# A change to a kernel

A Trainium2 kernel in raw Bass. Each change is traced through the code before it is run; then its result is given, and at the end why.

## The inputs

From the reference program:

~~~python
D_MODEL = 1024
BATCH = 1
SEQ = 1024
DEPTH = 1
CHUNK = 64
HEAD_DIM = 64
RWKV_WIDTH = D_MODEL // 2
RWKV_HEADS = RWKV_WIDTH // HEAD_DIM
ATTN_WIDTH = D_MODEL - RWKV_WIDTH
ATTN_HEADS = ATTN_WIDTH // HEAD_DIM
KV_HEADS = 2
GQA_GROUP = ATTN_HEADS // KV_HEADS
KV_WIDTH = KV_HEADS * HEAD_DIM
WINDOW = 128
WINDOW_CHUNKS = WINDOW // CHUNK
DECAY_LORA = 64
AAA_LORA = 64
GATE_LORA = 128
D_FF = -(-8 * D_MODEL // (3 * 256)) * 256
NORM_EPS = 1e-6
GN_EPS = 64e-5
L2_EPS = 1e-12
NEG_INF = -1e30
RWKV_IN_WIDTH = 3 * RWKV_WIDTH + DECAY_LORA + AAA_LORA + GATE_LORA
IN_WIDTH = RWKV_IN_WIDTH + ATTN_WIDTH + 2 * KV_WIDTH
kernel_name = "hybrid_rwkv7_swa_sink_alibi_block"
_drawn_inputs = setup_inputs
def setup_inputs(seed: int = 0) -> dict:
    key = jax.random.key(seed)
    ks = jax.random.split(key, 24)
    nrm = lambda k, shape, s: jax.random.normal(k, shape, jnp.float32) * s
    L = DEPTH
    return {
        "x": nrm(ks[0], (BATCH, SEQ, D_MODEL), 1.0),
        "norm_mix_g": 1.0 + nrm(ks[1], (L, D_MODEL), 0.02),
        "w_in": nrm(ks[2], (L, D_MODEL, IN_WIDTH), D_MODEL ** -0.5),
        "mu_shift": jax.random.uniform(ks[3], (L, RWKV_IN_WIDTH), jnp.float32),
        "w0": nrm(ks[4], (L, RWKV_WIDTH), 0.5),
        "w_up": nrm(ks[5], (L, DECAY_LORA, RWKV_WIDTH), DECAY_LORA ** -0.5),
        "a0": nrm(ks[6], (L, RWKV_WIDTH), 0.5),
        "a_up": nrm(ks[7], (L, AAA_LORA, RWKV_WIDTH), AAA_LORA ** -0.5),
        "g_up": nrm(ks[8], (L, GATE_LORA, RWKV_WIDTH), GATE_LORA ** -0.5),
        "k_k": 0.85 + nrm(ks[9], (L, RWKV_WIDTH), 0.05),
        "k_a": 1.0 + nrm(ks[10], (L, RWKV_WIDTH), 0.05),
        "r_k": nrm(ks[11], (L, RWKV_HEADS, HEAD_DIM), 0.1),
        "gn_g": 1.0 + nrm(ks[12], (L, RWKV_WIDTH), 0.02),
        "gn_b": nrm(ks[13], (L, RWKV_WIDTH), 0.02),
        "sinks": nrm(ks[14], (L, ATTN_HEADS), 1.0),
        "w_out": nrm(ks[15], (L, D_MODEL, D_MODEL), D_MODEL ** -0.5),
        "norm_ffn_g": 1.0 + nrm(ks[16], (L, D_MODEL), 0.02),
        "w_gate_up": nrm(ks[17], (L, D_MODEL, 2 * D_FF), D_MODEL ** -0.5),
        "w_down": nrm(ks[18], (L, D_FF, D_MODEL), D_FF ** -0.5),
        "norm_final_g": 1.0 + nrm(ks[19], (D_MODEL,), 0.02),
    }
def setup_inputs(seed=0):
    import zlib
    import numpy as np
    out = dict(_drawn_inputs(seed))
    spreads = {}
    factors = {'norm_mix_g': 3.053,
     'k_k': 36.311,
     'gn_g': 21.847,
     'gn_b': 21.98,
     'sinks': 25.272,
     'norm_ffn_g': 4.128,
     'norm_final_g': 8.056}
    for name, (base, spread) in spreads.items():
        noise = np.random.default_rng([zlib.crc32(name.encode()), seed]).standard_normal(out[name].shape)
        drawn = base * np.exp(spread * noise) if base else spread * noise
        out[name] = __import__('jax').numpy.asarray(drawn.astype(out[name].dtype))
    for name, factor in factors.items():
        out[name] = (out[name] * factor).astype(out[name].dtype)
    return out
~~~

## The kernel

This version passes the check below. Parts that the changes do not touch are left out, as marked.

~~~python
from contextlib import ExitStack
import numpy as np
import concourse.bass as bass
from concourse import mybir
ALU = mybir.AluOpType
ACT = mybir.ActivationFunctionType
AX_X = mybir.AxisListType.X
F32 = mybir.dt.float32
F32R = mybir.dt.float32r
U32 = mybir.dt.uint32
P = 128
T = 1024
D = 1024
NT = T // P
KD = D // P
# ... lines 16 to 22 left out
FF = 2816
HALF = 512
KF = FF // P // 2
CHUNKS = [(0, 4), (4, 8), (8, KF)]
# ... lines 27 to 63 left out
def hybrid_block(nc, x_t, par_in, w_in, w0, w_up, a_up, g_up, sinks, w_out, w_gate_up, w_down, norm_final_g,
                 consts, bias_in, out):
    root = ExitStack()
    def sem(name):
        return root.enter_context(nc.semaphore(name))
    BASE = (nc.sbuf_base + 31) // 32 * 32
    K = 1024
    def at(name, kb, shape, dt=F32):
        return nc.alloc_sbuf_tensor_at(name, shape, dt, offset=BASE + int(kb * K))
# ... lines 73 to 76 left out
    hb_dram = nc.dram_tensor("hid_scratch", (8, KF, P, HALF), F32, kind="Internal").ap()
    ws_dram = nc.dram_tensor("down_sums", (KD // 2, 4, P, KF * P), F32, kind="Internal").ap()
    d_i = nc.dram_tensor("inv_scratch", (2 * 64 * (16 * P + 16),), F32, kind="Internal").ap()
    with root:
        bank = [root.enter_context(nc.psum_tensor(f"bank{b}", [P, HALF], F32)) for b in range(8)]
        full = [sem(f"bank_full{b}") for b in range(8)]
        free = [sem(f"bank_free{b}") for b in range(8)]
        class Jobs:
# ... lines 85 to 108 left out
            def claim(self, pe, job, t):
                b = self.bank_of[job]
                pe.wait_ge(free[b], self.before(job, t))
                return bank[b]
            def done(self, mm, job):
                mm.then_inc(full[self.bank_of[job]], 1)
            def result(self, eng, job, t):
                b = self.bank_of[job]
                eng.wait_ge(full[b], self.before(job, t) + 1)
                return bank[b]
# ... lines 119 to 174 left out
        tm = at("tm", 112, [P, 2, HALF])
        vo = at("vo", 149.5, [P, W])
        st8 = at("st8", 148.5, [P, 10, H])
        snk = at("snk", 151.75, [P, H])
        mix = at("mix", 152, [P, 8, T])
        prod = at("prod", 184, [P, 2, HALF])
        sb = [at("scores0", 88, [P, H, BAND]), at("scores1", 197, [P, H, BAND]), at("scores2", 102, [P, H, BAND])]
        rnx = at("rnx", 116, [P, 2, 4, 2, HD])
        sgt0, einv0, ecs0 = at("sgt0", 197, [P, W]), at("einv0", 149.5, [P, NP, P]), small[:, 44:48]
        gT = vT
        KB = at("KB", 88, [P, H, 2, P])
        NB = [at("NB0", 128, [P, H, 2, P]), at("NB1", 96, [P, H, 2, P])]
        Ts1, Ts2 = at("Ts1", 104, [P, H, P]), at("Ts2", 108, [P, H, P])
        X, XT = at("X", 112, [P, H, P]), at("XT", 116, [P, H, P])
        ein, einv = at("ein", 120, [P, NP, P + 1]), at("einv", 123, [P, NP, P])
        bt, kt_, rs_, us_ = (at(n, kb, [P, W]) for n, kb in (("bt", 126), ("kt", 136), ("rs", 138), ("us", 140)))
        S, Sn = at("S", 142, [P, NP, P]), at("Sn", 144, [P, NP, P])
        oc, osq, on = at("oc", 146, [P, H, HD]), at("osq", 148, [P, H, HD]), at("on", 150, [P, H, HD])
        sgt, vtk = at("sgt", 188, [P, W]), at("vtk", 190, [P, W])
        sm = at("sm", 192, [P, 4, H])
        mean, var, rstd, expo = (sm[:, i, :] for i in range(4))
        ecs, ems, facs = (at(n, 192.25 + 0.125 * i, [P, NT, NP]) for i, n in enumerate(("ecs", "ems", "facs")))
        ar7 = at("ar7", 193, [P, 2, NP, P])
        LA, LV, LM, LY = (at(n, kb, [64, w]) for n, kb, w in (("LA", 203, 320), ("LV", 204.25, 320), ("LM", 205.5, 512),
                                                              ("LY", 192.75, 64)))
        lid = cst[0:64, C_LID:C_LID + 256]
        mhi, mlo = at("mhi", 8, [P, KD, T], F32R), at("mlo", 40, [P, KD, T], F32R)
        x1 = at("x1", 72, [P, KD, T])
        RING2 = 104
        x1hi, x1lo = at("x1hi", 128, [P, KD, T], F32R), at("x1lo", 160, [P, KD, T], F32R)
        xsq = at("xsq", 192, [P, 2, T])
        dg2 = at("dg2", 192, [P, NT, P])
        rsb2 = at("rsb2", 200, [P, T])
        rms2 = small[:, 48:56]
        sil = at("sil", 192, [P, T])
        hid = [at("hid0", 124, [P, T]), at("hid1", 196, [P, T])]
        gat = [at("gat0", 5.0625, [P, HALF]), at("gat1", 204, [P, HALF])]
        thi, tlo = at("thi", 8, [P, 4, 4, HALF], F32R), at("tlo", 40, [P, 4, 4, HALF], F32R)
        ahi, alo = at("ahi", 72, [P, 7, HALF], F32R), at("alo", 86, [P, 7, HALF], F32R)
        sum1, sum2 = at("sum1", 100, [P, HALF]), at("sum2", 102, [P, HALF])
        raw_a = at("raw_a", 104, [P, 4, HALF])
        strips = at("strips", 128, [P, 4, 2, HALF])
        strips_b = at("raw_b", 160, [P, 4, 2, HALF])
        raw_b = strips_b[:, :, 1, :]
        p1 = [strips[:, i, 1, :] for i in range(2)]
        p5, sum4 = (strips[:, i, 1, :] for i in (2, 3))
        wsum = at("wsum", 128, [P, 2, 4, HALF])
        rt = at("rt", 115.5, [P, 4, HALF])
        strips_c = at("land_e", 144, [P, 4, 2, HALF])
        hraw = at("hraw", 172, [P, KF, HALF])
        comb = [(at("ch0", 8, [P, KF, HALF], F32R), at("cl0", 40, [P, KF, HALF], F32R)),
                (at("ch1", 128, [P, KF, HALF], F32R), at("cl1", 150, [P, KF, HALF], F32R))]
        dw_raw = [at("dwr0", 104, [P, KF, P]), at("dwr1", 109.5, [P, KF, P])]
        dw_hi = [at("dwh0", 72, [P, KF, P], F32R), at("dwh1", 78, [P, KF, P], F32R)]
        dw_lo = [at("dwl0", 86, [P, KF, P], F32R), at("dwl1", 92, [P, KF, P], F32R)]
        q1 = [at(f"q1_{q}", kb, [P, HALF]) for q, kb in enumerate((100, 102, 84, 98))]
        def quarter(name, *kbs):
            return [at(f"{name}_{q}", kb, [P, HALF]) for q, kb in enumerate(kbs)]
        blocks = {(1, 0): quarter("c12", 30, 32, 34, 36), (1, 1): quarter("c22", 62, 64, 66, 68),
                  (0, 0): quarter("c11", 38, 70, 116, 118), (0, 1): quarter("c21", 120, 122, 124, 126)}
        res = [at("res0", 196, [P, HALF]), at("res1", 198, [P, HALF])]
# ... lines 236 to 242 stand in the diff
                self.raw = at(f"{tag}_raw", kb, [P, 2, KD, P])
                self.hi = at(f"{tag}_whi", kb + 8, [P, 2, KD, P], F32R)
                self.lo = at(f"{tag}_wlo", kb + 16, [P, 2, KD, P], F32R)
                self.landed = [sem(f"{tag}_landed{s}") for s in range(2)]
                self.hi_ready = sem(f"{tag}_hi")
                self.lo_ready = sem(f"{tag}_lo")
        class Layer:
            def __init__(self, ring, view, kt, turns, follows=None, banks=(0, 1, 2, 3), prev=None):
                self.first = follows.n if follows else 0
                self.ring, self.view, self.kt, self.t0, self.n = ring, view, kt, ring.turns - self.first, self.first + turns
                ring.turns += turns
                self.J = Jobs([(f"{s}{h}", banks[2 * s + h]) for s in range(2) for h in range(2)])
                self.J.end(turns)
                self.J.start = [n - self.first * per for n, per in zip(self.J.start, self.J.per)]
                self.follows, self.prev = follows, prev
            def load(self, sp, s, turn, tile, rows=0, first=False):
                if not first:
                    sp.wait_ge(self.ring.lo_ready, 2 * turn + (2 * self.t0 + s - 1))
                sp.dma_start(self.ring.raw[:, s, 0:self.kt, :],
                             self.view[bass.ds(tile, 1), :, rows:rows + self.kt, :].rearrange("o p k c -> (o p) k c")
                             ).then_inc(self.ring.landed[s], 16)
            def split_hi(self, act, s, turn, first=False):
                act.wait_ge(self.ring.landed[s], 16 * turn + (16 * self.t0 + 16))
                if isinstance(turn, int) and turn == self.first and self.follows is not None:
                    self.follows.J.result(act, f"{s}1", turn - 1)
                elif isinstance(turn, int) and turn == 0 and self.prev is not None:
                    self.prev.J.result(act, f"{s}1", self.prev.n - 1)
                elif not first:
                    act.wait_ge(full[self.J.bank_of[f"{s}1"]], self.J.before(f"{s}1", turn))
                act.activation(self.ring.hi[:, s, 0:self.kt, :], self.ring.raw[:, s, 0:self.kt, :], ACT.Copy
                               ).then_inc(self.ring.hi_ready, 1)
            def split_lo(self, dve, s, turn):
                dve.wait_ge(self.ring.hi_ready, 2 * turn + (2 * self.t0 + s + 1))
                dve.tensor_tensor(self.ring.lo[:, s, 0:self.kt, :], self.ring.raw[:, s, 0:self.kt, :],
                                  self.ring.hi[:, s, 0:self.kt, :].bitcast(F32), ALU.subtract
                                  ).then_inc(self.ring.lo_ready, 1)
            def products(self, pe, s, turn, ahi, alo, ready=None, after=None):
                for half in range(2):
                    self.half(pe, s, half, turn, ahi, alo, ready if half == 0 else None)
                    if after is not None:
                        after(half)
            def half(self, pe, s, half, turn, ahi, alo, ready=None):
                pe.wait_ge(self.ring.lo_ready, 2 * turn + (2 * self.t0 + s + 1))
                o = self.J.claim(pe, f"{s}{half}", turn)
                c = slice(half * HALF, half * HALF + HALF)
                n, i = 3 * self.kt, 0
                for k in range(self.kt):
                    if ready is not None:
                        ready(k)
                    for wpart, apart in ((self.ring.hi, ahi), (self.ring.hi, alo), (self.ring.lo, ahi)):
                        mm = pe.matmul(o[:, :], wpart[:, s, k, :], apart[:, k, c], start=i == 0, stop=i == n - 1)
                        i += 1
                self.J.done(mm, f"{s}{half}")
            def some(self, pe, s, half, turn, ahi, alo, ks, low, high, ready):
                if low == 0:
                    pe.wait_ge(self.ring.lo_ready, 2 * turn + (2 * self.t0 + s + 1))
                    self.J.claim(pe, f"{s}{half}", turn)
                c = slice(half * HALF, half * HALF + HALF)
                for n in range(low, high):
                    if s == half == 0:
                        ready(n)
                    for i, (wpart, apart) in enumerate(((self.ring.hi, ahi), (self.ring.hi, alo), (self.ring.lo, ahi))):
                        mm = pe.matmul(bank[self.J.bank_of[f"{s}{half}"]][:, :], wpart[:, s, ks[n], :], apart[:, ks[n], c],
# ... lines 306 to 334 left out
        def stage1_sync(sp):
            for k in range(KD):
                sp.dma_start(xin[:, k, :], x_t[:, k, :]).then_inc(s_x[k], 16)
                if k == 0:
                    sp.dma_start(par[:, :], par_in).then_inc(s_par, 16)
                    for s in range(2):
                        IN0.load(sp, s, 0, s, first=True)
            sp.dma_start(cst[:, :], consts).then_inc(s_cst, 16)
        def stage1_scalar(act):
# ... lines 344 to 363 left out
            for k in range(KD):
                if k >= 4:
                    act.wait_ge(s_acc1, max(1, k - 4))
                act.activation(xsq0[:, k % 4, :], xin[:, k, :], ACT.Square).then_inc(s_sqk, 1)
# ... lines 368 to 370 left out
            ins = act.activation(small[:, 8:16], b[:, 0:NT], ACT.Sqrt, bias=small[:, 32:33], scale=1.0 / D)
            JR.read(ins, "col")
        def stage1_tensor(pe):
            def ready(k):
                pe.wait_ge(s_hl, k + 1)
            def part(s, k):
                for half in range(2):
                    c = slice(half * HALF, half * HALF + HALF)
                    b = IN0.J.claim(pe, f"{s}{half}", 0) if k == 0 else bank[2 * s + half]
# ... lines 380 to 413 left out
        def stage1_vector(dve):
# ... lines 415 to 436 left out
            for k in range(1, KD):
# ... lines 438 to 440 left out
                dve.tensor_tensor(rsb[:, :], xsq0[:, 0, :] if k == 1 else rsb[:, :], xsq0[:, k % 4, :], ALU.add
# ... lines 442 to 480 left out
        def down_sums(pool):
            for n, (q, (k0, k1)) in enumerate(SUMS):
                w11, w12, w21, w22 = (wsum[:, n % 2, i, 0:(k1 - k0) * P] for i in range(4))
                pool.wait_ge(s_raw[n % 2], 32 * (n // 2) + 32)
                pool.tensor_tensor(w22, w21, w22, ALU.add).then_inc(s_sums, 1)
# ... lines 486 to 536 left out
        def stage2_scalar(act):
# ... lines 538 to 542 left out
            def squares(p):
                if p:
                    act.wait_ge(s_ssp, p)
                act.activation(sq[:, :], kT[:, p, :], ACT.Square, scale=par[:, R_KK + p:R_KK + p + 1]).then_inc(s_sqr, 1)
# ... lines 547 to 579 left out
        def stage2_vector(dve):
            order = steps.on(dve)
            order(dve.memset(praw[:, :, 0:4], 0.0))
# ... lines 583 to 590 left out
            def shift(s, turn, dst, mu, layer=IN):
# ... lines 592 to 596 left out
                order(dve.tensor_tensor(pdif[:, :], praw[:, s, 3:3 + T], praw[:, s, 4:4 + T], ALU.subtract))
                dve.scalar_tensor_tensor(dst, pdif[:, :], mu, praw[:, s, 4:4 + T], ALU.mult, ALU.add
# ... lines 599 to 602 left out
            for i, layer in enumerate((IN0, IN1)):
                order.tile(i, 2)
# ... lines 605 to 608 left out
            with dve.Fori(2, nsh - 1) as i:
                order.tile(i, 2)
# ... lines 611 to 613 left out
            order.leave(nsh - 1)
# ... lines 615 to 618 left out
            order(dve.memset(vpad[:, 0:HD], 0.0))
            order(dve.memset(vpad[:, HD + T:], 0.0))
# ... lines 621 to 635 left out
            def decay(*tiles):
                for n in tiles:
# ... lines 638 to 640 left out
                    VT.read(dve.tensor_tensor(sgo[:, n % 2, :], b[:, :], w0b[:, :], ALU.add), f"sg{n}")
# ... lines 642 to 652 left out
            order(dve.tensor_scalar(omka, par[:, R_KA:R_KA + NP], -1.0, 1.0, ALU.mult, ALU.add))
# ... lines 654 to 656 left out
        def stage2_tensor(pe):
# ... lines 658 to 666 left out
            def sums(p):
# ... lines 668 to 670 left out
                for t in range(NT):
                    mm = pe.matmul(bank[7][:, 8 * t + 2 * p:8 * t + 2 * p + 2], sq[:, t * P:(t + 1) * P],
# ... lines 673 to 706 left out
        class Plan:
            def __init__(self, order):
                self.at, count = {}, list(Jobs.base)
                for job, t, b in order:
# ... lines 711 to 713 left out
            def claim(self, pe, job, t):
                b, n = self.at[job, t]
                pe.wait_ge(free[b], n)
                return bank[b]
            def done(self, mm, job, t):
                mm.then_inc(full[self.at[job, t][0]], 1)
            def result(self, eng, job, t):
                b, n = self.at[job, t]
                eng.wait_ge(full[b], n + 1)
                return bank[b]
            def bank(self, job, t):
                return bank[self.at[job, t][0]]
# ... lines 726 to 770 left out
        def stage3_tensor(pe):
# ... lines 772 to 799 left out
            def body(t, live, prep, ahead):
# ... lines 801 to 814 left out
                def values(p):
# ... lines 816 to 818 left out
                    for e in range(2):
                        for j in range(2):
                            mm = pe.matmul(bank[6][HD * e:HD * e + HD, p * P:(p + 1) * P],
# ... lines 822 to 866 left out
        def stage3_scalar(act):
# ... lines 868 to 888 left out
            def body(t, live, prep, ahead):
                n = t + 1
                def exps(*hs):
# ... lines 892 to 894 left out
                    for h in hs:
# ... lines 896 to 898 left out
                        act.activation(sb[n % 3][:, h, :], sb[n % 3][:, h, :], ACT.Exp, bias=st8[:, k + 1, h:h + 1],
                                       accum_out=st8[:, k + 3, h:h + 1]).then_inc(s_pe, 1)
# ... lines 901 to 917 left out
                if live:
                    p, c = unit(t)
                    act.wait_ge(s_gm, t + 1)
                    A.read(act.activation(vT[:, p, c], bank[7][:, :], ACT.Copy, scale=par[:, R_GG + p:R_GG + p + 1]), "g", t)
# ... lines 922 to 943 left out
        def stage3_vector(dve):
            order = steps.on(dve)
# ... lines 946 to 950 left out
            def body(t, live, prep, ahead):
                n, m = t + 1, t + 2
                p, c = unit(n)
                if live:
# ... lines 955 to 957 left out
                    order(dve.tensor_tensor(st8[:, k, :], st8[:, k, :], st8[:, k - 1, :], ALU.add))
# ... lines 959 to 964 left out
                if prep:
# ... lines 966 to 970 left out
                    order(dve.tensor_tensor(kT[:, p, c], kT[:, p, c], tm[:, n % 2, :], ALU.mult))
# ... lines 972 to 975 left out
                if ahead:
# ... lines 977 to 982 left out
                    for q in range(NP):
                        b = A.result(dve, f"sc{q}", m)
                        for i in range(2):
                            h = 4 * (q // 2) + q % 2 + 2 * i
                            ins = dve.tensor_tensor_reduce(sc[:, h, c0:BAND], b[:, i * BAND + c0:(i + 1) * BAND],
                                                           bias[:, h, c0:BAND], HD ** -0.5, snk[:, h:h + 1], ALU.add, ALU.max,
# ... lines 989 to 992 left out
                if prep:
                    order(dve.scalar_tensor_tensor(ab[:, p, c], kkn[:, p, c], -1.0, ab[:, p, c], ALU.mult, ALU.mult))
# ... lines 995 to 998 left out
                    dve.scalar_tensor_tensor(mix[:, p, c], mix[:, p, c], par[:, R_GB + p:R_GB + p + 1], b[:, :],
                                             ALU.add, ALU.mult).then_inc(s_gm, 1)
# ... lines 1001 to 1151 left out
        def cleared(pool, first, end):
# ... lines 1153 to 1156 left out
            for n, (m, value) in enumerate(((expo, -0.5), (NB[0][:, :, :, :], 0.0), (S[:, :, :], 0.0),
                                            (NB[1][:, :, :, :], 0.0), (Ts1[:, :, :], 0.0), (KB[:, :, :, :], 0.0),
                                            (Ts2[:, :, :], 0.0), (Sn[:, :, :], 0.0))):
                if first <= n < end:
# ... lines 1161 to 1165 left out
        def stage5_gpsimd(pool):
            cleared(pool, 5, 8)
            pool.wait_ge(s_z5, 8)
            for t in range(NT):
                pool.wait_ge(s_var, t + 1)
                pool.sem_inc(s_seen, 1)
                pool.tensor_scalar(rstd, var, 1.0 / HD, GN_EPS, ALU.mult, ALU.add).then_inc(s_rstd, 1)
# ... lines 1173 to 1306 left out
        def stage5_scalar(act):
# ... lines 1308 to 1318 left out
            for t in range(NT):
# ... lines 1320 to 1330 left out
                act.activation(rs_[low, :], bank[0][low, :], ACT.Copy).then_inc(s_rlow, 1)
                act.wait_ge(s_u, t + 1)
                act.activation(us_[low, :], bank[2][low, :], ACT.Copy).then_inc(s_ulow, 1)
# ... lines 1334 to 1337 left out
                if last:
                    for s in range(2):
                        OUT.split_hi(act, s, 0, first=True)
# ... lines 1341 to 1347 left out
                act.activation(osq[:, :, :], oc[:, :, :], ACT.Square).then_inc(s_osq, 1)
                if t + 1 < NT - 1:
                    tokens(t + 1)
        def stage5_vector(dve):
            order = steps.on(dve)
# ... lines 1353 to 1362 left out
            def updates(n, t):
                for g in range(2):
                    b = C.result(dve, f"y{n}{g}", t).rearrange("p (h n) -> p h n", h=4)
                    v = halves(XT[:, 4 * g:4 * g + 4, :], n, 1)
                    C.read(dve.tensor_tensor(v, halves(b, n, 1), v, ALU.add), f"y{n}{g}", t)
            def lanes(t):
# ... lines 1369 to 1382 left out
                def square(start, w):
                    return LY[:, start:start + w * w].rearrange("p (k j) -> p k j", k=w)
# ... lines 1385 to 1387 left out
                order(dve.tensor_tensor(LV[:, 0:n], LA[:, 0:n], lid, ALU.add))
                order(dve.tensor_tensor(diag(LV, 2, 17), diag(LV, 2, 17), two, ALU.add))
                order(dve.tensor_tensor(two_b, diag(LA, 1, 1), diag(LV, 19, 16), ALU.mult))
                for k in range(2):
                    v = diag(LV, 3, 1)[:, :, 0]
                    order(dve.tensor_tensor(v, v, two_b[:, :, k], ALU.add))
                for w, count in ((4, 2), (8, 1)):
# ... lines 1395 to 1398 left out
                    order(ins)
                    order(dve.tensor_reduce(LY[:, 0:count * w * w],
                                            LM[:, 0:count * w ** 3].rearrange("p (i k) -> p i k", k=w), AX_X, ALU.add))
                    for o, cu, sq_ in at_:
                        ins = dve.tensor_tensor(cube(cu, w), left(block(LV, o, w), w), right(square(sq_, w), w), ALU.mult)
                    order(ins)
                    for o, cu, sq_ in at_:
                        ins = dve.tensor_reduce(block(LV, o + w, w), cube(cu, w), AX_X, ALU.add)
                    order(ins)
                rows = LM.rearrange("p (i a j) -> p a i j", a=2, j=BLK)
                order(dve.tensor_copy(rows[:, 0, :, :], LV[:, 0:n].rearrange("p (i j) -> p i j", i=BLK)))
# ... lines 1410 to 1414 left out
            def outputs(t):
# ... lines 1416 to 1420 left out
                dve.tensor_tensor(mix[:, 0:NP, tok(t)], oc[:, :, :].rearrange("p (a b) n -> p a (b n)", a=NP),
                                  mix[:, 0:NP, tok(t)], ALU.add).then_inc(s_mix, 1)
# ... lines 1423 to 1432 left out
            for t in range(NT):
# ... lines 1434 to 1454 left out
                if not last:
# ... lines 1456 to 1458 left out
                    for e in range(2):
                        r = slice(HD * e, HD * e + HD)
                        ins = dve.tensor_tensor(Sn[r, :, r], b[r, :].rearrange("p (a n) -> p a n", a=NP)[:, :, r],
                                                S[r, :, r], ALU.add)
# ... lines 1463 to 1467 left out
                order(dve.tensor_reduce(mean, o, AX_X, ALU.add))
                order(dve.tensor_scalar(mean, mean, 1.0 / HD, None, ALU.mult))
# ... lines 1470 to 1476 left out
                dve.tensor_reduce(var, osq[:, :, :], AX_X, ALU.add).then_inc(s_var, 1)
# ... lines 1478 to 1503 left out
        def stage6_sync(sp):
# ... lines 1505 to 1507 left out
            for s in range(2):
                OUT.load(sp, s, 0, s, first=True)
# ... lines 1510 to 1543 left out
        def stage6_scalar(act):
# ... lines 1545 to 1551 left out
            for k in range(KD):
# ... lines 1553 to 1558 left out
                act.activation(xsq[:, k % 2, :], x1[:, k, :], ACT.Square).then_inc(s_xsq, 1)
# ... lines 1560 to 1566 left out
            N2.read(act.activation(rms2, b[:, 0:NT], ACT.Sqrt, bias=small[:, 32:33], scale=1.0 / D), "col")
# ... lines 1568 to 1570 left out
        def stage6_vector(dve):
            for n in range(4, KD):
                mix_low(dve, n)
            def add_squares(k):
# ... lines 1575 to 1577 left out
                dve.tensor_tensor(rsb2[:, :], xsq[:, 0, :] if k == 1 else rsb2[:, :], xsq[:, k % 2, :], ALU.add
                                  ).then_inc(s_acc, 1)
            for k in range(KD):
# ... lines 1581 to 1584 left out
                for half in range(2):
                    b = OUT.J.result(dve, f"{s}{half}", turn)
                    v = x1[:, k, half * HALF:(half + 1) * HALF]
                    OUT.J.read(dve.tensor_tensor(v, b[:, :], v, ALU.add), f"{s}{half}")
# ... lines 1589 to 1612 left out
        s_raw, s_sums, s_ahi, s_alo, s_part = [sem("s7_raw0"), sem("s7_raw1")], sem("s7_sums"), sem("s7_ahi"), sem(
# ... lines 1614 to 1622 left out
        gu_order, slot, place, parts = [], {}, {}, {}
        for i, j in enumerate(("p1", "p6", "p5", "p2", "p7", "p3", "p4")):
            slot[j] = i
        def count_products():
# ... lines 1627 to 1632 left out
            for c, q in enumerate(q for q in run if q[0] in ("p1", "p6", "p5", "p7")):
                parts[q] = c
# ... lines 1635 to 1639 left out
        TURN = ("p1", "p6", "p7", "p5", "p3", "p2", "p4")
# ... lines 1641 to 1644 left out
        D2 = Plan([("p1", q, 4 + q) for q in range(4)] + [("y", q, q) for q in range(4)] + [("z", q, 4 + q) for q in range(4)]
# ... lines 1646 to 1654 left out
        def product_done(eng, j, n):
            if (j, n) in parts:
                eng.wait_ge(s_part, parts[j, n] + 1)
# ... lines 1658 to 1669 left out
        def load_weights(sp, m):
            j, q = TURN[m // 4], m % 4
# ... lines 1672 to 1675 left out
            else:
                o, k = {"p1": (2 * q, 0), "p2": (2 * q, KF), "p4": (2 * q + 1, KF)}[j]
                src = w_down[o, :, k:k + KF, :]
            sp.dma_start(dw_raw[m % 2][:, :, :], src).then_inc(ring2.landed[m % 2], 16)
        def load_hidden(sp, j, c, dst):
            k0, k1 = CHUNKS[c]
            sp.dma_start(dst, hb_dram[HB[TURN[j]], k0:k1, :, :].rearrange("k p n -> p k n")).then_inc(s_hland[c], 16)
        def unit_done(eng, m):
            j, q = TURN[m // 4], m % 4
            if j in PART2:
                eng.wait_ge(s_part, len(parts) + PART2[j] + q + 1)
            else:
                D2.result(eng, CHAIN2[j], q)
# ... lines 1689 to 1720 left out
        def stage7_sync(sp):
# ... lines 1722 to 1729 left out
            def spill(f):
                sp.wait_ge(s_hida, f + 1)
                sp.wait_ge(s_hidb, f + 1)
                dst = hb_dram[0:8:7, f, :, :] if f < KF else hb_dram[1:3, f - KF, :, :]
# ... lines 1734 to 1749 left out
            for n in range(PAIRS):
# ... lines 1751 to 1758 left out
                k = n + 1 - KF
                if k >= 0:
                    keep_sums(k)
                if 0 <= k + 1 < KF:
# ... lines 1763 to 1773 left out
            sp.wait_ge(s_tst, 16 * (KF - 1))
# ... lines 1775 to 1777 left out
            keep_sums(KF - 1)
            sp.wait_ge(s_tst, 16 * KF)
            load_hidden(sp, 1, 2, hraw[:, 8:KF, :])
        def stage7_gpsimd(pool):
            for n in range(PAIRS):
# ... lines 1783 to 1788 left out
                pool.tensor_tensor(sum1[:, :], r[:, 2, :], r[:, 3, :], ALU.add).then_inc(s_sums, 1)
# ... lines 1790 to 1796 left out
        def stage7_scalar(act):
# ... lines 1798 to 1823 left out
            def keep_p1(n):
# ... lines 1825 to 1827 left out
                act.activation(p1[n % 2], V.bank("X", n)[:, :], ACT.Copy).then_inc(s_p1, 1)
# ... lines 1829 to 1831 left out
            for n in range(PAIRS):
# ... lines 1833 to 1838 left out
                act.activation(p5, V.bank("Z", n)[:, :], ACT.Copy).then_inc(s_p5, 1)
# ... lines 1840 to 1860 left out
        def stage7_vector(dve):
# ... lines 1862 to 1885 left out
            def first_sums(f):
                k = f - KF
# ... lines 1888 to 1892 left out
            def second_sums(f):
                k = f - KF
# ... lines 1895 to 1913 left out
            for n in range(PAIRS):
                f, more = n + PLAIN, n + 1 < PAIRS
                h = hid_of(f)
                x, y, z = (V.bank(name, n)[:, :] for name in ("X", "Y", "Z"))
# ... lines 1918 to 1920 left out
                dve.tensor_tensor(gat[1][:, :], y, p1[n % 2], ALU.add).then_inc(s_u2, 1)
# ... lines 1922 to 1924 left out
                if f - 1 >= KF:
# ... lines 1926 to 1932 left out
                if more:
                    low("p5", n + 1)
                    if f - 1 >= KF:
# ... lines 1936 to 1941 left out
                dve.tensor_tensor(h[:, highs], y, p1[n % 2], ALU.add).then_inc(s_u3, 1)
# ... lines 1943 to 1946 left out
                dve.tensor_tensor(h[:, highs], h[:, highs], p5, ALU.add).then_inc(s_c22, 1)
# ... lines 1948 to 1951 left out
                V.read(dve.tensor_tensor(gat[1][:, :], z, gat[1][:, :], ALU.add), "Z", n)
# ... lines 1953 to 1961 left out
                product_done(dve, "p4", n)
                V.read(dve.tensor_tensor(h[:, lows], y, p1[n % 2], ALU.add), "Y", n)
                dve.wait_ge(s_sil, 2 * f + 2)
                dve.wait_ge(s_c22, n + 1)
                dve.tensor_tensor(h[:, highs], h[:, highs], sil[:, highs], ALU.mult).then_inc(s_hidb, 1)
                V.emptied(dve, "Y", n)
                dve.tensor_tensor(h[:, lows], h[:, lows], sil[:, lows], ALU.mult).then_inc(s_hida, 1)
                if n + 2 < PAIRS:
                    low("p1", n + 2)
                elif not more:
                    weights_low(dve, 1)
                    first_sums(f)
                    second_sums(f)
        def stage7_tensor(pe):
            GUC.products_late(pe, 0, x1hi, x1lo, lambda k: pe.wait_ge(s_x1lo, k + 1), norm2_tensor(pe))
            for s in range(2):
                GUC.products(pe, s, 1, x1hi, x1lo)
            early, late = slice(0, HALF), slice(HALF, T)
            half_of = {"p1": (x1hi[:, 0:4, early], x1lo[:, 0:4, early]), "p2": (x1hi[:, 4:8, early], x1lo[:, 4:8, early]),
                       "p3": (x1hi[:, 4:8, late], x1lo[:, 4:8, late])}
            for i, j in enumerate(("p6", "p5", "p7", "p4")):
                half_of[j] = thi[:, i, :, :], tlo[:, i, :, :]
            def product(j, n):
                pe.wait_ge(s_alo, place[j, n] + 1)
                name = CHAIN[j]
                b, opens = V.bank(name, n), j in ("p1", "p6", "p5")
                if opens:
                    V.claim(pe, name, n)
                else:
                    pe.wait_ge({"p2": s_p1, "p7": s_u2, "p3": s_p5, "p4": s_u3}[j], n + 1)
                whi, wlo = (m[:, slot[j], :].rearrange("p (k c) -> p k c", k=4) for m in (ahi, alo))
                bhi, blo = half_of[j]
                for k in range(4):
                    for i, (w, m) in enumerate(((whi, bhi), (whi, blo), (wlo, bhi))):
                        mm = pe.matmul(b[:, :], w[:, k, :], m[:, k, :], start=opens and k == 0 and i == 0,
                                       stop=not (j, n) in parts and k == 3 and i == 2, skip_group_check=True)
                if (j, n) in parts:
                    mm.then_inc(s_part, 1)
                else:
                    V.done(mm, name, n)
            pe.wait_ge(s_tlo, 4)
            product("p1", 0)
            for n in range(PAIRS):
                product("p6", n)
                product("p5", n)
                product("p2", n)
                product("p7", n)
                product("p3", n)
                if n + 1 < PAIRS:
                    product("p1", n + 1)
                product("p4", n)
        s_gf, s_sq8, s_sum, s_rms, s_inv, s_fa, s_fb, s_out = (
            sem(f"s8_{n}") for n in ("gain", "sq", "sum", "rms", "inv", "fin_a", "fin_b", "out"))
        UNITS = [(4, NT), (0, 2), (2, 4)]
        def side(t, g):
            return fin[:, t, :].rearrange("p (a b c) -> p a b c", b=2, c=P)[:, :, g, :]
        def gain(g):
            return gfin.rearrange("p (a b c) -> p a b c", b=2, c=P)[:, :, g, :]
        def tiles(ap):
            return ap.rearrange("p (a c) -> p a c", c=P)
        def by_tokens(pe, half, g, first=0, end=4):
# ... lines 2023 to 2032 stand in the diff
                if i >= 2:
                    sp.wait_ge(s_added, i - 1)
                sp.dma_start(res[i % 2][:, :], x_dram[:, 2 * q + o, half * HALF:(half + 1) * HALF]).then_inc(s_res[i % 2], 16)
            for m in range(2, 4 * len(TURN)):
                j, q = m // 4, m % 4
                if m + 2 < 4 * len(TURN):
                    load_weights(sp, m + 2)
                jj, c = (j + 1, 2) if q == 0 else (j + 2, q - 2)
                if c >= 0 and 2 <= jj < len(TURN):
                    sp.wait_ge(s_cl, 3 * jj - 3 + c + 1)
                    load_hidden(sp, jj, c, landed(jj, c))
                if m == 10:
                    spilled(sp, FF // P - 1)
                    residual(0)
                    residual(1)
                elif m >= 14:
                    residual(m - 12)
                if m == 24:
                    sp.wait_ge(s_cl, 3 * len(TURN))
                    sp.dma_start(gfin[:, :], norm_final_g.unsqueeze(0).to_broadcast([P, D])).then_inc(s_gf, 16)
            for i, t in enumerate((4, 5, 6, 7, 0, 1, 2, 3)):
                sp.wait_ge(s_fa, i + 1)
                if t >= 4:
                    sp.wait_ge(s_pg, 4 * NT + i + 1)
                else:
                    sp.wait_ge(s_fb, t + 1)
                sp.dma_start(out[0, t * P:(t + 1) * P, :], fin[:, t, :]).then_inc(s_out, 16)
            sp.wait_ge(s_out, 16 * NT)
        def stage8_gpsimd(pool):
            pool.wait_ge(s_inv, 1)
            for n in range(4):
                t = 4 + n
                D2.emptied(pool, "f11", n)
                pool.tensor_scalar(side(t, 1), side(t, 1), st[:, 3, t:t + 1], None, ALU.mult).then_inc(s_pg, 1)
        def stage8_tensor(pe):
            for m in range(4 * len(TURN)):
                j, q = m // 4, m % 4
                name = TURN[j]
                chain, opens = CHAIN2[name], name in ("p1", "p6", "p5", "p2")
                hi, lo = comb[j % 2]
                pe.wait_ge(ring2.lo_ready, W0 + m + 1)
                if opens:
                    D2.claim(pe, chain, q)
                else:
                    pe.wait_ge(s_pread, {"p7": 0, "p4": 4, "p3": 8}[name] + q + 1)
                b = D2.bank(chain, q)
# ... lines 2079 to 2085 stand in the diff
                                       stop=name not in PART2 and k == KF - 1 and i == 2, skip_group_check=True)
                if name in PART2:
                    mm.then_inc(s_part, 1)
                else:
                    D2.done(mm, chain, q)
                if 24 <= m < 27:
                    by_tokens(pe, *((1, 0), (1, 1), (0, 0))[m - 24])
            by_tokens(pe, 0, 1, 3, 4)
        def stage8_scalar(act):
            def square(half, g, n):
# ... lines 2096 to 2101 stand in the diff
                act.wait_ge(s_sum, u + 1)
                act.activation(st[:, 2, c], st[:, 2, c], ACT.Sqrt, bias=small[:, 32:33], scale=1.0 / D).then_inc(s_rms, 1)
            def first_columns(u):
                act.wait_ge(s_inv, u + 1)
                for t in range(*UNITS[u]):
                    act.activation(side(t, 0), tiles(xo[:, t, :]), ACT.Copy, scale=st[:, 3, t:t + 1]).then_inc(s_fa, 1)
            for m in range(4 * len(TURN)):
                j, q = m // 4, m % 4
                if 1 <= m < 4 * len(TURN) - 1:
                    weights_high(act, m + 1)
                if q and j + 1 < len(TURN):
                    hidden_high(act, j + 1, q - 1)
                if j == 0:
                    b = D2.result(act, "p1", q)
                    D2.read(act.activation(q1[q][:, :], b[:, :], ACT.Copy), "p1", q)
                if m >= 25:
                    for n in range(4):
                        square(*((1, 0), (1, 1), (0, 0))[m - 25], n)
                if m == 26:
# ... lines 2121 to 2130 stand in the diff
        def stage8_vector(dve):
            order = steps.on(dve)
            def scale_of(half):
                return rsb2[:, half * HALF:(half + 1) * HALF]
            def final(c, half, i):
                order(dve.tensor_tensor(c, c, scale_of(half), ALU.mult))
                dve.wait_ge(s_res[i % 2], 16 * (i // 2) + 16)
                dve.tensor_tensor(c, c, res[i % 2][:, :], ALU.add).then_inc(s_added, 1)
            def combine(m):
                name, q = TURN[m // 4], m % 4
                a = q1[q][:, :]
                c12, c22, c11, c21 = (blocks[k][q][:, :] for k in ((1, 0), (1, 1), (0, 0), (0, 1)))
                if name == "p1":
                    return
                unit_done(dve, m)
                b = D2.bank(CHAIN2[name], q)[:, :]
                if name == "p6":
                    D2.emptied(dve, "p1", q)
                    dve.tensor_tensor(c12, b, a, ALU.add).then_inc(s_pread, 1)
                elif name == "p7":
                    dve.tensor_tensor(c22, b, a, ALU.add).then_inc(s_pread, 1)
                elif name == "p5":
                    dve.wait_ge(s_pread, 4 + q + 1)
                    dve.tensor_tensor(c22, b, c22, ALU.add).then_inc(s_pread, 1)
                    dve.wait_ge(s_pread, 8 + q + 1)
                    final(c22, 1, q)
                elif name == "p3":
                    D2.read(dve.tensor_tensor(c12, b, c12, ALU.add), "z", q)
                    D2.emptied(dve, "z", q)
                    final(c12, 1, 4 + q)
                elif name == "p2":
                    if q == 0:
                        dve.wait_ge(s_tst, 16 * KF)
                    D2.read(dve.tensor_tensor(c11, b, a, ALU.add), "x", q)
                    D2.emptied(dve, "x", q)
                    final(c11, 0, 8 + q)
                elif q < 3:
                    if q == 0:
                        spilled(dve, FF // P - 2)
                    order(dve.tensor_tensor(c21, b, a, ALU.add))
                    final(c21, 0, 12 + q)
                else:
                    order(dve.tensor_tensor(c21, b, scale_of(0), ALU.mult))
                    dve.tensor_tensor(c21, c21, a, ALU.add).then_inc(s_added, 1)
            def gained(half, g):
                dve.wait_ge(s_gf, 16)
                for n in range(4):
                    t = 4 * half + n
                    b = D2.result(dve, f"f{half}{g}", n)
                    dve.wait_ge(s_sq8, {(1, 0): 0, (1, 1): 4, (0, 0): 8}[half, g] + n + 1)
                    D2.read(dve.tensor_tensor(side(t, 1) if g else tiles(xo[:, t, :]), tiles(b), gain(g), ALU.mult),
# ... lines 2182 to 2188 stand in the diff
                dve.wait_ge(s_rms, u + 1)
                dve.reciprocal(st[:, 3, c], st[:, 2, c]).then_inc(s_inv, 1)
                dve.wait_ge(s_inv, u + 1)
            def last_columns(t):
                b = D2.result(dve, "f01", t)
                dve.scalar_tensor_tensor(side(t, 1), tiles(b), st[:, 3, t:t + 1], gain(1), ALU.mult, ALU.mult
                                         ).then_inc(s_fb, 1)
            for m in range(4 * len(TURN)):
                j, q = m // 4, m % 4
                if 1 <= m < 4 * len(TURN) - 1:
                    weights_low(dve, m + 1)
                if q and j + 1 < len(TURN):
                    hidden_low(dve, j + 1, q - 1)
                if m >= 25:
                    gained(*((1, 0), (1, 1), (0, 0))[m - 25])
                if m == 26:
                    total(0)
                    inverse(0)
                if m == 27:
                    a = q1[3][:, :]
                    order(dve.tensor_tensor(a, a, scale_of(0), ALU.mult))
# ... lines 2210 to 2215 stand in the diff
            total(2)
            last_columns(1)
            inverse(2)
            last_columns(2)
            last_columns(3)
        with nc.Block() as block:
            @block.sync
            def _(sp):
                for stage in (stage1_sync, stage2_sync, stage3_sync, stage5_sync, stage6_sync, stage7_sync, stage8_sync):
                    stage(sp)
            @block.gpsimd
            def _(pool):
                for stage in (stage2_gpsimd, stage3_gpsimd, stage5_gpsimd, stage7_gpsimd, stage8_gpsimd):
                    stage(pool)
            @block.tensor
            def _(pe):
                for stage in (stage1_tensor, stage2_tensor, stage3_tensor, stage5_tensor, stage6_tensor, stage7_tensor,
                              stage8_tensor):
                    stage(pe)
            @block.scalar
            def _(act):
                for stage in (stage1_scalar, stage2_scalar, stage3_scalar, stage5_scalar, stage6_scalar, stage7_scalar,
                              stage8_scalar):
                    stage(act)
            @block.vector
            def _(dve):
                for stage in (stage1_vector, stage2_vector, stage3_vector, stage5_vector, stage6_vector, stage7_vector,
                              stage8_vector):
                    stage(dve)
def by_tiles(w):
    rows, cols = w.shape
    return np.ascontiguousarray(w.reshape(rows // P, P, cols // P, P).transpose(2, 1, 0, 3))
def packed(inputs):
    a = {name: np.asarray(v) for name, v in inputs.items()}
    rows = [a[n][0].reshape(-1, P) for n in ("mu_shift", "a0", "k_k", "k_a", "r_k", "gn_g", "gn_b", "norm_mix_g",
                                             "norm_ffn_g")]
    given = {"x_t": np.ascontiguousarray(a["x"][0].reshape(T, KD, P).transpose(2, 1, 0)),
             "par": np.ascontiguousarray(np.concatenate(rows).T)}
    for n in ("w_in", "w0", "w_up", "a_up", "g_up", "sinks", "w_out", "w_gate_up", "w_down", "norm_final_g"):
        tiled = n in ("w_in", "w_out", "w_gate_up", "w_down")
        given[n] = by_tiles(a[n][0]) if tiled else np.ascontiguousarray(a[n])
    return given
def kernel(**inputs):
    import concourse.bacc as bacc
    from concourse.bass_utils import run_bass_kernel_spmd
    nc = bacc.Bacc("TRN2", target_bir_lowering=False, num_devices=1)
    arrays, args = {}, []
    given = packed(inputs)
    given.update(consts=constants(), alibi=alibi())
    for name, a in given.items():
        arrays[f"in_{name}"] = a
        args.append(nc.dram_tensor(f"in_{name}", a.shape, mybir.dt.from_np(a.dtype), kind="ExternalInput").ap())
    args.append(nc.dram_tensor("out_0", (1, T, D), F32, kind="ExternalOutput").ap())
    hybrid_block(nc, *args)
    r = run_bass_kernel_spmd(nc, [arrays], core_ids=[0])
    return r.results[0]["out_0"]
~~~

## The check

Each version is built for the chip and then run in the instruction-level simulator with its race detector on. The run must end, and the outputs must be finite and agree with the reference within bounds. A version can fail by a data race, a semaphore race, a deadlock, NaN or inf, wrong values, a read of memory that it has not written, or a refusal by the build. The simulator fills memory that was never written with NaN and refuses most reads of bytes that still belong to an earlier tile.

## Change 1, to the kernel above

~~~diff
--- before.py
+++ after.py
@@ -236,7 +236,7 @@
         fin = at("fin", 128, [P, NT, D])
         xo = at("xo", 160, [P, NT, HALF])
         gfin = at("gfin", 176, [P, D])
-        st = at("st", 180, [P, 4, NT])
+        st = at("st", 180, [P, 5, NT])
         class Ring:
             def __init__(self, tag, kb):
                 self.turns = 0
@@ -2023,10 +2023,14 @@
             pe.wait_ge(s_added, {(1, 1): 4, (1, 0): 8, (0, 0): 12, (0, 1): 12 + end}[half, g])
             for n in range(4):
                 b = D2.bank(f"f{half}{g}", n) if first else D2.claim(pe, f"f{half}{g}", n)
+                if first:
+                    pe.wait_ge(s_sq8, 12 + n + 1)
                 for q in range(first, end):
                     mm = pe.transpose(b[:, q * P:(q + 1) * P], blocks[half, g][q][:, n * P:(n + 1) * P], ident)
                 if end == 4:
                     D2.done(mm, f"f{half}{g}", n)
+                else:
+                    mm.then_inc(s_part, 1)
         def stage8_sync(sp):
             def residual(i):
                 q, (o, half) = i % 4, ((1, 1), (0, 1), (0, 0), (1, 0))[i // 4]
@@ -2079,7 +2083,7 @@
                 for k in range(KF):
                     if q == 0 and k % 4 == 0:
                         pe.wait_ge(s_cl, 3 * j + k // 4 + 1)
-                    if m == 4 * len(TURN) - 1 and k == KF - 2:
+                    if m == 4 * len(TURN) - 1 and k == 7:
                         by_tokens(pe, 0, 1, 0, 3)
                     for i, (w, a) in enumerate(((dw_hi, hi), (dw_hi, lo), (dw_lo, hi))):
                         mm = pe.matmul(b[:, :], w[m % 2][:, k, :], a[:, k, :], start=opens and k == 0 and i == 0,
@@ -2096,6 +2100,14 @@
                 t = 4 * half + n
                 b = D2.result(act, f"f{half}{g}", n)
                 act.activation(fin[:, t, g * HALF:(g + 1) * HALF], b[:, :], ACT.Square, accum_out=st[:, g, t:t + 1]
+                               ).then_inc(s_sq8, 1)
+            def square_three(n):
+                act.wait_ge(s_part, len(parts) + 12 + n + 1)
+                act.activation(fin[:, n, HALF:HALF + 3 * P], D2.bank("f01", n)[:, 0:3 * P], ACT.Square,
+                               accum_out=st[:, 4, n:n + 1]).then_inc(s_sq8, 1)
+            def square_last(n):
+                b = D2.result(act, "f01", n)
+                act.activation(fin[:, n, HALF + 3 * P:D], b[:, 3 * P:HALF], ACT.Square, accum_out=st[:, 1, n:n + 1]
                                ).then_inc(s_sq8, 1)
             def root(u):
                 c = slice(*UNITS[u])
@@ -2121,10 +2133,12 @@
                     root(0)
                 if m == 27:
                     first_columns(0)
+                    for n in range(4):
+                        square_three(n)
             for n in range(3):
-                square(0, 1, n)
+                square_last(n)
             root(1)
-            square(0, 1, 3)
+            square_last(3)
             first_columns(1)
             root(2)
             first_columns(2)
@@ -2182,7 +2196,7 @@
                             f"f{half}{g}", n)
             def total(u):
                 t0, t1 = UNITS[u]
-                dve.wait_ge(s_sq8, (8, 14, 16)[u])
+                dve.wait_ge(s_sq8, (8, 18, 20)[u])
                 dve.tensor_tensor(st[:, 2, t0:t1], st[:, 0, t0:t1], st[:, 1, t0:t1], ALU.add).then_inc(s_sum, 1)
             def inverse(u):
                 c = slice(*UNITS[u])
@@ -2210,6 +2224,8 @@
                     dve.wait_ge(s_res[1], 16 * 7 + 16)
                     order(dve.tensor_tensor(a, a, res[1][:, :], ALU.add))
                 combine(m)
+            dve.wait_ge(s_sq8, 16)
+            order(dve.tensor_tensor(st[:, 0, 0:4], st[:, 0, 0:4], st[:, 4, 0:4], ALU.add))
             total(1)
             inverse(1)
             last_columns(0)
~~~

### Trace

1. The hunks in order.
   - `st` grows from `[P, 4, NT]` to `[P, 5, NT]` at 180 KiB.
   - `by_tokens` gains a PE wait on `s_sq8` when `first` is set, and a `s_part` increment when `end != 4`.
   - The early call `by_tokens(pe, 0, 1, 0, 3)` moves from k = 9 to k = 7 of m = 27.
   - `square_three` (writes `fin`, `st[:, 4]`) and `square_last` (writes `fin`, `st[:, 1]`) are new on ScalarE.
   - The ScalarE loop calls `square_three` four times at m = 27, and the tail uses `square_last`.
   - `total` waits for 8, 18, 20.
   - VectorE adds `st[:, 4, 0:4]` into `st[:, 0, 0:4]` after `s_sq8` reaches 16.

2. `st` size: 5 * 8 * 4 = 160 bytes from 180 KiB. `gfin` covers 176 to 180 KiB and ends where `st` starts; `fin` ends at 160 and `xo` at 176. Bytes 128 to 159 of `st` lie inside `hraw` (172 to 194 KiB, row 4 at 180), as do the old 128 bytes. The last `hraw` use would be in turn j = 5 (`hidden_low(dve, j + 1, ...)` through m = 23). The row 4 write follows `s_part`, which follows PE's `s_added` wait for 15, which VectorE meets at m = 26. The growth meets no live tile in the printed map.

3. Does the new `s_part` threshold count rightly? In stage 8, `if name in PART2: mm.then_inc(s_part, 1)`. The `PART2` table is left out. The chains can be formed from `s_pread`: p7 follows p6's reader, p4 follows p7's, p3 follows p5's. The units read in the middle of a chain are therefore p6, p7 and p5, and `combine` gives only the final p3, p2 and p4 the `D2` handling. That is 3 * 4 = 12 increments after `len(parts)`. The transposes give 13, 14, 15, 16, matching `len(parts) + 12 + n + 1` for n = 0..3. All increments come from PE matmuls, and the Trainium skill's TensorE page states that MATMULs complete in program order, so one increment on the q = 2 transpose covers all three. The older `unit_done` thresholds end at `len(parts) + 12`, all reached earlier. The count holds.

4. `s_sq8` count. ScalarE squares (1,0), (1,1), (0,0) at m = 25, 26, 27: values 4, 8, 12. `square_three(0..3)` gives 13 to 16, `square_last(0..2)` gives 17 to 19, `square_last(3)` gives 20. PE waits 13..16 for n = 0..3. `total(1)` needs tokens 0 and 1, that is 18; `total(2)` needs 20; `total(0)` keeps 8. `gained` waits up to 12, unchanged. All increments are on one in-order queue.

5. Can the new waits form a cycle? At PE m = 27, k = 7, `by_tokens` waits `s_added >= 15`. Those come from p4 q = 0..2 in `combine(24..26)`; q = 2 needs PE's m = 26 product, already issued. `D2.claim` waits for earlier readers of the f01 banks, the latest printed being `gained(0,0)` at VectorE m = 27, before `combine(27)`. It needs `s_sq8` 12 and the f00 result from PE m = 26. Neither needs the end of m = 27.
   ScalarE at m = 27 runs `square(0, 0, n)`, `first_columns(0)` (needs `s_inv` 1, given at VectorE m = 26), then `square_three(0..3)`, needing only the early transposes. PE finishes k = 7..10, signals y, VectorE raises `s_added` to 16, and PE starts the fourth column with `s_sq8` 13..16 reachable. No cycle.

6. Tail cycle: ScalarE does `square_last(0..2)` to 19, then `root(1)` waits `s_sum >= 2`. VectorE waits 16, adds, then `total(1)` waits 18: met. `inverse(1)` waits `s_rms` 2 from `root(1)`. `square_last(3)` then gives 20; `first_columns(1)` waits `s_inv` 2, available. `total(2)` after `last_columns(0)` waits 20: met. `root(2)` and `inverse(2)` follow. It ends.

7. PSUM bank conflict between `square_three(n)` and the fourth transpose in the same bank? PE has `pe.wait_ge(s_sq8, 12 + n + 1)` before that transpose, attached to the completed read for that n. While ScalarE reads bank n, PE writes other f01 banks or the open y bank for q = 3. The f01 bank table is left out, but y q = 3 was already open around these transposes in the old placement, with claims and bank choices unchanged by moving k. The f01 claim also waits for prior users. Against VectorE: `last_columns(0)` comes after `root(1)`, hence after `square_last(0)`; VectorE may read f01 token 0 while ScalarE reads token 3, separate jobs held live at once and so in separate banks. `last_columns(1)` to `(3)` follow `s_sq8` 20. Closed by lines.

8. Are columns 0:384 valid when read? Transposes q = 0, 1, 2 write `b[:, 0:384]` before `s_part`. The last writes 384:512. A transpose with a start clears written bits, not data, per the skill's PSUM page, so VectorE later reads all 512 intact; nothing accumulates there. The inputs c21 q = 0..2 are complete by `s_added` 15, and q = 3 by 16.

9. `fin` dumps. `square_three(n)` writes 384 floats at `fin[:, n, 512:896]`, inside 128 to 144 KiB, over `ch1`. Turn j = 6 uses `comb[0]`; `comb[1]` was last read at PE m = 23, before the `s_part` values awaited. Blocks stand at 116 to 128 KiB and below, clear of it. `first_columns(0)` wrote tokens 4..7 only, so the dump does not touch finished output. `last_columns(0)` overwrites `side(0, 1)` after `s_sq8` 18, covering dumps for token 0 (9, 13, 17). Tokens 1..3 come after 20. `first_columns(1)` and `(2)` follow the dumps on ScalarE through the `s_inv` chain.

10. Values. Row 0 holds the first 512 columns' squares, row 4 the next 384, row 1 the last 128. `order(dve.tensor_tensor(st[:, 0, 0:4], ...))` makes row 0 plus row 4 once, `total` adds row 1. Tokens 4..7 are not touched, as the slice is 0:4. `square_last` writes rather than extends row 1 for tokens 0..3, which no earlier call filled. The VectorE read-after-write from the add into `total(1)` matters, since the skill says the automatic per-op DRAIN gives no such safety; `order` wraps it, the same wrapper that `final` relies on between dependent ops, though its body is left out. `total` writes row 2 only.

11. Legality: ScalarE reads fp32 PSUM and writes fp32 SBUF with a `[P, 1]` accumulator. Slices 0:384 and 384:512 are within one bank. VectorE operands are fp32 SBUF on all partitions.

12. Weighing: counts, waits and bytes agree. The riskiest access is ScalarE's partial read of the f01 bank ahead of PE's fourth transpose, closed by `pe.wait_ge(s_sq8, 12 + n + 1)` and `act.wait_ge(s_part, len(parts) + 12 + n + 1)`. The residual doubt is in the left-out `PART2` and bank table. A pass is forecast.

Verdict before the run: it passes the check (chance of passing: 90 in 100).

### Result

The version passed the check. It also gave the right result on a Trainium2 chip.

## Why change 1 passed

A near version failed with a data race:

~~~text
PsumBankConflict: PSUM bank conflict (core 0): PE WRITE(bank4) and the earlier Activation READ(bank4) both use PSUM bank 4, partitions 0-31, and nothing orders them: the earlier instruction is Activation instruction #748 and engine PE is only synchronized with Activation instructions through #743.
Prior Instruction I-9552 : ACT Activation wait:S[s7_part]>=93 out=[dt.float32@fin_174_set+512:[[8192, 128], [1, 384]], dt.float32@st_177_set+32:[[40, 128], [1, 1]]] in=[dt.float32@bank4_set:[[512, 128], [1, 384]], 0, 1, 0] func=ActivationFunctionType.Square  update:S[s8_sq]++1
[cut]
~~~

From that version to this one:

~~~diff
--- before.py
+++ after.py
@@ -2024,4 +2024,6 @@
             for n in range(4):
                 b = D2.bank(f"f{half}{g}", n) if first else D2.claim(pe, f"f{half}{g}", n)
+                if first:
+                    pe.wait_ge(s_sq8, 12 + n + 1)
                 for q in range(first, end):
                     mm = pe.transpose(b[:, q * P:(q + 1) * P], blocks[half, g][q][:, n * P:(n + 1) * P], ident)
~~~

The place most easily broken is each f01 bank. ScalarE's `square_three(n)` reads columns 0:384 while PE is soon to write columns 384:512 of the same bank with the fourth transpose. Disjoint columns do not help: the message counts conflicts by bank and partitions, and the Trainium skill's PSUM page gives bank × quadrant. Before that transpose PE otherwise waits for `s_added` 16, which VectorE raises and which says nothing about ScalarE's read. The line `pe.wait_ge(s_sq8, 12 + n + 1)` closes this. The twelve `square` calls give 12 and `square_three(n)` gives 13 + n, so PE writes the f01 bank of tile n only after ScalarE's read of it completes.

The near version lacks exactly that wait. Its message names the ScalarE read with `s7_part` >= 93, 384 columns and `st` offset 32, which is `square_three(0)`, and an unordered PE write to bank 4. That write is the fourth transpose for n = 0: the added waits stand only before the fourth transposes, which are PE's last writes, and with them the conflict is gone.

In the other direction, `act.wait_ge(s_part, len(parts) + 12 + n + 1)` holds the read until the first three transposes are done.

The trace in hindsight. The forecast was right. Two side remarks are false, and neither changes a count or the verdict. Step 3 says that `combine` gives p4 the `D2` handling, but its p4 branches call neither `D2.read` nor `D2.emptied`; only those for p3 and p2 call both, and p6 calls `D2.emptied` for p1. Step 10 says that row 0 holds the squares of the first 512 columns, but `side` and `gain` show that g = 0 is the even 128-column blocks, so row 4 holds blocks 1, 3 and 5 and row 1 holds block 7 for tokens 0 to 3; the sum over all columns is the same. Step 7 decided it: it named the bank shared by `square_three(n)` and the fourth transpose, and the line that the near version lacks. Recounted, the numbers of steps 3, 4 and 6 hold: `s_part` offsets 13 to 16, `s_sq8` 12, then 13 to 16, 17 to 19 and 20. Step 2's 160 bytes agree with the message's stride of 40 floats. Step 3 inferred `PART2` from printed waits, step 7 rested on the left-out f01 bank table, and step 10 on the left-out body of `order`. The pass settles these doubts for the check. The printed threshold 93 gives `len(parts)` = 80 under the trace's formula.

To carry over. When one engine starts reading part of a PSUM bank before another engine has written the rest, check that the later write waits on a semaphore raised by that read. Disjoint columns of the same bank and partitions do not separate the two.
